# A change to a kernel

A Trainium2 kernel in raw Bass. Each change is traced through the code before it is run; then its result is given, and at the end why.

## The inputs

From the reference program:

~~~python
D_MODEL = 1024
BATCH = 1
SEQ = 256
DEPTH = 2
CHUNK = 64
Q_BLOCK = 128
HEAD_DIM = 64
ATTN_HEADS = D_MODEL // 128
CONV_GROUPS = D_MODEL // 256
HGRN_HEADS = D_MODEL // 256
CONV_WIDTH = 3
ATTN_W = ATTN_HEADS * HEAD_DIM
CONV_C = CONV_GROUPS * HEAD_DIM
HGRN_W = HGRN_HEADS * HEAD_DIM
D_MIX = ATTN_W + CONV_C + HGRN_W
IN_SIZES = (ATTN_W, ATTN_W, ATTN_W, ATTN_HEADS,
            CONV_C, CONV_C, CONV_C,
            HGRN_W, HGRN_W, HGRN_W, HGRN_W)
D_IN = sum(IN_SIZES)
IN_SPLITS = [int(v) for v in np.cumsum(IN_SIZES)[:-1]]
D_FF = (7 * D_MODEL) // 2
N_EXPERTS = 8
TOP_K = 2
N_DENSE = (DEPTH + 1) // 2
N_MOE = DEPTH // 2
EPS = 1e-6
FORGET_BIAS_MEAN = 3.0
MASK_VALUE = -1e30
MASK_LOG_DECAY = -1e4
TINY = 1e-30
GRID_W = 64
A_HEADS = 8
A_KV_HEADS = 2
A_GROUP = A_HEADS // A_KV_HEADS
A_HEAD_DIM = 64
AXIAL_THETA = 10000.0
B_HEADS = 8
B_QK_DIM = 32
B_V_DIM = 2 * B_QK_DIM
B_ROT_DIM = B_QK_DIM // 4
ROPE_THETA = 500000.0
C_HEADS = 8
C_Q_RANK = 384
def setup_inputs(seed=0):
    out = dict(first_inputs(seed))
    for name, value in second_inputs(seed + 1).items():
        if name != "x":
            out[name + "_2"] = value
    return out
def setup_inputs(seed=0):
    import zlib
    import numpy as np
    out = dict(_drawn_inputs(seed))
    spreads = {}
    factors = {'hgrn_lb_logits': 6.948,
     'moe_router_b': 4.407,
     'ln1_g_2': 6.103,
     'a_q_norm_2': 8.0,
     'a_k_norm_2': 8.0,
     'b_lambda_2': 5.302,
     'b_subln_2': 8.0,
     'c_q_norm_2': 8.0,
     'c_kv_norm_2': 8.0,
     'ln2_g_2': 3.248,
     'final_g_2': 2.739}
    for name, (base, spread) in spreads.items():
        noise = np.random.default_rng([zlib.crc32(name.encode()), seed]).standard_normal(out[name].shape)
        drawn = base * np.exp(spread * noise) if base else spread * noise
        out[name] = __import__('jax').numpy.asarray(drawn.astype(out[name].dtype))
    for name, factor in factors.items():
        out[name] = (out[name] * factor).astype(out[name].dtype)
    return out
~~~

## The kernel

This version passes the check below. Parts that the changes do not touch are left out, as marked.

~~~python
import itertools
from contextlib import ExitStack
import numpy as np
import concourse.bass as bass
from concourse import mybir
F32 = mybir.dt.float32
F32R = mybir.dt.float32r
ACT = mybir.ActivationFunctionType
ALU = mybir.AluOpType
AX = mybir.AxisListType.X
P = 128
S = 256
NT = S // P
D = 1024
DK = D // P
# ... lines 16 to 21 stand in the diff
RAW = 4
SPLIT = 3
LEAD = 2
EPS = 1e-6
TINY = 1e-30
LN_CUT = 2.0 ** -60
NEG = -1e30
LEVELS = 8
PB = 4
# ... lines 31 to 37 left out
QW = NOPE + ROT
MIX1 = 17
MIX2 = 37
U_FIRST = 2 * MIX1 + 3 * G1
# ... lines 42 to 46 left out
U_MOE = PER_G * NG
U_SECOND = U_FIRST + U_MOE
U_ALL = U_SECOND + 2 * (MIX2 + 2 * G2)
MOE_ORDER = [0, 1, 2, 3]
# ... lines 51 to 53 left out
V1 = dict(norm_mix=(0, 8), norm_ffn=(8, 16), mix_gain=(16, 24), qg=(24, 25), kg=(25, 26),
          conv=(26, 32), fbias=(32, 40), wf=(40, 104))
V1N = 104
V2 = dict(ln1=(0, 8), ln2=(8, 16), aq=(16, 17), ak=(17, 18), bsub=(18, 19), cq=(19, 22),
# ... lines 58 to 64 stand in the diff
        self.n = 0
    def next(self, k=1):
        self.n += k
        return self.n
class Counts:
    def __init__(self):
        self.of = {}
    def next(self, sem, k=1):
        return self.of.setdefault(sem.name, Count()).next(k)
# ... lines 74 to 82 stand in the diff
        self.then, self.layer, self.wide, self.half_tanh = then, layer, wide, half_tanh
def build(nc, io):
    ctx = ExitStack()
    with ctx:
        def sem(name):
            return ctx.enter_context(nc.semaphore(name))
# ... lines 89 to 101 left out
        flogit_done, flogit_taken, softplus_done, lsf_ready, dcum_done, decay_taken, decay_rest = (
            sem(n) for n in ("flogit_done", "flogit_taken", "softplus_done", "lsf_ready", "dcum_done",
                             "decay_taken", "decay_rest"))
        lb_shifted, lb_ready, rq_gated = sem("lb_shifted"), sem("lb_ready"), sem("rq_gated")
# ... lines 106 to 113 stand in the diff
        rk_turned, rk_ready, cum_done, cum_exped, decayed_ready = (
            sem(n) for n in ("rk_turned", "rk_ready", "cum_done", "cum_exped", "decayed_ready"))
        level_done, level_masked, level_added, cross_done, cross_taken, hgrn_done, hgrn_taken = (
# ... lines 117 to 149 left out
        top = (nc.sbuf_base + 63) // 64 * 64
        def at(name, shape, offset, dtype=F32):
            return nc.alloc_sbuf_tensor_at(name, shape, dtype, offset=offset)
        def rows(shape):
            n = 4
            for x in shape[1:]:
                n *= x
            return (n + 31) // 32 * 32
        class Region:
            def __init__(self, start):
                self.top = start
            def put(self, name, shape, dtype=F32):
                t = at(name, shape, self.top, dtype)
                self.top += rows(shape)
                return t
# ... lines 165 to 175 left out
        v2 = base.put("v2", [P, DEPTH, V2N])
        vx = base.put("vx", [P, 8 + 64 + 8 + 64])
        selT = base.put("selT", [16, DK, P], F32R)
        ident = base.put("ident", [P, P])
# ... lines 180 to 186 left out
        selw = base.put("selw", [P, DK, 16])
# ... lines 188 to 191 left out
        arena = base.top
        c1 = Region(arena)
        v1 = c1.put("v1", [P, DEPTH, V1N])
        PS = ctx.enter_context(nc.psum_tensor("PS", [P, 8, 512], F32))
        def banks(b, n):
            return PS[:, b:b + n, :].rearrange("p b c -> p (b c)")
        def pair(t, i):
            return t[:, 2 * i:2 * i + 2, :].rearrange("p t s -> p (t s)")
        def flat(t):
            return t[:].rearrange("p t s -> p (t s)")
# ... lines 202 to 211 stand in the diff
        yT = c1.put("yT", [P, DK, S])
        rgs = c1.put("rgs", [P, 2, S])
        rw = Region(c1.top)
# ... lines 215 to 221 left out
        rd = Region(rw.top)
# ... lines 223 to 227 left out
        r = Region(rd.top)
        uhi = [r.put("uhi1", [P, DK, S], F32R)]
        ulo = [r.put("ulo1", [P, DK, S], F32R)]
# ... lines 231 to 246 stand in the diff
        ke = rh.put("ke", [P, 2, LEVELS, P])
        kx = rh.put("kx", [P, 2, P])
        assert rh.top <= rd.top + (PB + 2) * rows([P, 4, S])
# ... lines 250 to 252 left out
        ry = Region(rw.top)
        yhi = ry.put("yhi", [P, DK, S], F32R)
        ylo = ry.put("ylo", [P, DK, S], F32R)
        rf = Region(c1.top)
# ... lines 257 to 344 left out
        def fox_heads(l):
            jobs = []
            for t in range(NT):
                for c in range(2):
                    def head(i, c=c):
                        return 4 * c + SLOT[i]
                    def operands(i, t=t, head=head):
                        h = head(i)
                        lo = HD * (h % 2)
                        return (qkT[lo:lo + HD, h // 2, t * P:(t + 1) * P],
# ... lines 355 to 362 stand in the diff
            return jobs
        def axial_heads():
            jobs = []
            for t in range(NT):
                for c in range(2):
                    def operands(i, t=t, c=c):
                        h, lo = 4 * (i // 2) + 2 * c + i % 2, HD * (i // 2)
                        return qa[lo:lo + HD, h % 4, t * P:(t + 1) * P], qa[lo:lo + HD, 4, :]
                    jobs.append(Heads(operands,
                                      value=lambda i, b: va[:, b, i // 2 * HD:(i // 2 + 1) * HD],
                                      place=lambda i: (HD * (i % 2), i // 2),
                                      dst=y2[:, c:4:2, t * P:(t + 1) * P]))
            return jobs
        def four_heads(t, c, operands, value, y_tiles, less=None):
            return Heads(lambda i: operands(4 * c + SLOT[i], t),
                         value=value and (lambda i, b: value(4 * c + SLOT[i], b)),
                         place=lambda i: (HD * (SLOT[i] % 2), SLOT[i] // 2),
                         dst=y2[:, y_tiles + 2 * c:y_tiles + 2 * c + 2, t * P:(t + 1) * P], less=less)
        def diff_heads():
            jobs = []
            for t in range(NT):
                for c in range(2):
                    for part in range(2):
                        def operands(h, t, part=part):
                            lo = HD * (h % 2) + 32 * part
                            return qkb[lo:lo + 32, h // 2, t * P:(t + 1) * P], qkb[lo:lo + 32, 4 + h // 2, :]
                        jobs.append(four_heads(
                            t, c, operands, (lambda h, b: vb[:, b, h * HD:(h + 1) * HD]) if part else None, 4,
                            less=nlam[:, 2:3] if part else None))
# ... lines 392 to 404 left out
        def sync_program(sp):
            def load(s):
                if s >= RAW:
                    sp.wait_ge(lo_ready, s - RAW + 1)
                if U_FIRST <= s < U_SECOND:
                    src = io["wm"][MOE_ORDER[s - U_FIRST]]
                else:
                    src = io["ws"][s if s < U_FIRST else s - U_MOE]
                sp.dma_start(raw[s % RAW][:], src).then_inc(raw_landed[s % RAW], 16)
            load(0)
            sp.dma_start(v1[:], io["v1"]).then_inc(v1_loaded, 16)
            for j in range(DK // 2):
                sp.dma_start(xT[:, 2 * j:2 * j + 2, :], io["xT"][:, 2 * j:2 * j + 2, :]).then_inc(x_loaded[j], 16)
            load(1)
# ... lines 419 to 425 stand in the diff
                load(s)
            sp.wait_ge(expert_added, 4 * NE)
            flag = sp.value_load(overflow[0:1, 0:1], min_val=0, max_val=1)
            with sp.If(flag > 0):
                for r in range(1, ROUNDS):
                    with sp.Fori(0, NE) as e:
                        for i in range(PER_G * GE):
                            n = (r - 1) * U_MOE + i
                            sp.wait_ge(over_used, e * (PER_G * GE) + (n + 1))
                            sp.dma_start(slow_raw[:], io["wm"][bass.ds(e * (PER_G * GE) + i, 1), :, :].rearrange(
                                "a p n -> p (a n)")).then_inc(over_landed, 16)
                sp.wait_ge(over_added, 4 * NE * (ROUNDS - 1))
            for name in TABLES2:
                sp.dma_start(tables[name][:], io[name]).then_inc(tables_loaded, 16)
            for s in range(U_SECOND + RAW, U_ALL):
                load(s)
            for j in range(DK // 2):
                sp.wait_ge(h_scaled, 4 * 4 + j + 1)
                sp.dma_start(io["out"][:, 2 * j:2 * j + 2, :], hT[:, 2 * j:2 * j + 2, :]).then_inc(stored, 16)
            sp.wait_ge(stored, 16 * (DK // 2))
        def scalar_program(act):
# ... lines 447 to 449 left out
            def after(sem, k=1):
                act.wait_ge(sem, C.next(sem, k))
# ... lines 452 to 454 left out
            def split_hi(s):
# ... lines 456 to 458 left out
                act.activation(whi[s % SPLIT][:], raw[s % RAW][:], ACT.Copy).then_inc(hi_ready, 1)
# ... lines 460 to 473 left out
            def split_x(i, j):
                gain = norm_gain(i)
                x_pair(i, j)
                dst, done = (hhi, h_hi) if i % 2 else (uhi[i // 4], u_hi)
# ... lines 478 to 484 left out
            def root(bank, columns=False):
                after(summed)
                if columns:
                    act.activation(rcol[:, 0:NT], PS[:, bank + 1, 0:NT], ACT.Sqrt, bias=epsc[:],
                                   scale=1.0 / D).then_inc(col_rooted, 1)
                act.activation(rstd[:], PS[:, bank, 0:S], ACT.Sqrt, bias=epsc[:], scale=1.0 / D).then_inc(rooted, 1)
            def split_normed():
                for j in range(DK // 2):
                    after(h_scaled)
                    act.activation(hhi[:, 2 * j:2 * j + 2, :], hT[:, 2 * j:2 * j + 2, :], ACT.Copy).then_inc(h_hi, 1)
            def out_of(bank, dst, scale=1.0, func=ACT.Copy, wide=None):
                act.wait_ge(unit_used, take())
                src = PS[:, bank, :] if wide is None else PS[:, bank, :].rearrange("p (t c) -> p t c", t=wide)
                act.activation(dst, src, func, scale=scale).then_inc(drained, 1)
# ... lines 499 to 505 left out
            def take_out(filled):
                if filled:
                    f, used = filled
                    act.wait_ge(unit_used, used)
                    src = PS[:, 7, :] if f.wide is None else PS[:, 7, :].rearrange("p (t c) -> p t c", t=f.wide)
                    if f.half_tanh is not None:
                        act.activation(f.half_tanh, src, ACT.Tanh, scale=0.5)
                    act.activation(f.dst, src, f.func, scale=f.scale).then_inc(drained, 1)
                    C.next(drained)
            def head_square(src, sq):
                act.activation(sq, src, ACT.Square).then_inc(hn_squared, 1)
            def head_root(bank, rows_, scale):
                after(hn_summed)
                act.activation(rs[0:rows_, :], PS[0:rows_, bank, 0:S], ACT.Sqrt, bias=epsc[0:rows_, :],
                               scale=scale).then_inc(hn_rooted, 1)
# ... lines 521 to 525 left out
            def attention(jobs, pbs, pts, fill_every=1, halves=(), early=None, behind=None):
                turned_before, mixed_before = C.now(turned), C.now(mixed)
                turns = list(itertools.accumulate(j.value is not None for j in jobs))
                k = 0
                for n in range(len(jobs) + 2):
# ... lines 531 to 535 left out
                    if n < len(jobs):
                        j, pb, b, w = jobs[n], pbs[n % PB], 2 * (n % 2), jobs[n].keys
                        sp = PS[:, b:b + 2, :].rearrange("p b (h k) -> p b h k", h=2)
                        m, z = stat[:, n % PB, 0:4], stat[:, n % PB, 4:8]
                        if n >= PB:
# ... lines 541 to 548 stand in the diff
                        after(mixed)
                        act.activation(jobs[n - 2].dst, PS[:, 6, 0:2 * P].rearrange("p (t q) -> p t q", t=2),
                                       ACT.Copy).then_inc(mixed_out, 1)
                        C.next(mixed_out)
                    if 1 <= n <= len(jobs) and jobs[n - 1].value:
                        kb = jobs[n - 1].keys // P
                        tp = banks(4, 2).rearrange("p (h b q) -> p h b q", h=4, b=NT)
                        after(turned)
                        if k >= 2:
                            act.wait_ge(mixed, mixed_before + k - 1)
                        act.activation(pts[k % 2][:, :, 0:kb, :], tp[:, :, 0:kb, :], ACT.Copy).then_inc(pt_ready, 1)
# ... lines 560 to 563 left out
            def first_mixer(l):
# ... lines 565 to 584 left out
                act.activation(flat(rk), PS[:, 4, :], ACT.Copy).then_inc(rk_ready, 1)
                cum_exp()
                out_of(7, pair(qkT, 0))
                z, a, e = (ft[:, i, :].rearrange("p (t h) -> p t h", t=NT) for i in range(3))
                after(flogit_taken)
                step(act.activation(a, z, ACT.Abs))
                step(act.activation(e, a, ACT.Exp, scale=-1.0))
                act.activation(a, e, ACT.Ln, bias=1.0).then_inc(softplus_done, 1)
# ... lines 593 to 601 stand in the diff
                out_of(7, vtok[:, :, 0:UC], wide=NT)
                cum_exp()
                head_root(5, 16, 1.0 / HD)
                C.next(hn_applied, 4)
# ... lines 606 to 608 left out
                act.activation(aX.rearrange("p (b s) -> p b s", b=2), PS[:, 0:2, 0:2 * P], ACT.Copy).then_inc(cross_taken, 1)
                out_of(6, flat(cb))
                after(hgrn_done)
                act.activation(pair(yT, 3), PS[:, 5, :], ACT.Copy).then_inc(hgrn_taken, 1)
# ... lines 613 to 620 left out
                def split_y(j):
                    act.activation(yhi[:, 2 * j:2 * j + 2, :], yT[:, 2 * j:2 * j + 2, :], ACT.Copy).then_inc(y_hi, 1)
                attention(fox_heads(l), pb1, pt1, behind=early_norm)
                act.wait_ge(mixed_out, C.now(mixed_out))
# ... lines 625 to 647 left out
            def out_to_router():
# ... lines 649 to 651 left out
                for j in range(DK // 2):
# ... lines 653 to 656 left out
                    act.activation(xg[:, 2 * j, :], xT[:, 2 * j, :], ACT.Copy, scale=gain(2 * j)).then_inc(gained_act, 1)
            def router():
                after(logits_done)
                act.activation(rs[0:NE, :], PS[0:NE, 0, 0:S], ACT.Copy).then_inc(logits_out, 1)
                after(summed)
                act.activation(rcol[:, 0:NT], PS[:, 1, 0:NT], ACT.Sqrt, bias=epsc[:], scale=1.0 / D).then_inc(col_rooted, 1)
# ... lines 663 to 667 left out
                act.activation(ex, ex, ACT.Exp).then_inc(logits_exped, 1)
                token_rows(1)
            def token_rows(t):
                act.activation(rows_hi_T[:, t, :], banks(4 + 2 * t, 2), ACT.Copy, scale=rcol[:, t:t + 1]).then_inc(rows_hi, 1)
            def cum_exp():
                after(cum_done)
                act.activation(qe[:].rearrange("p g l s -> p (g l s)"), banks(0, 4), ACT.Exp).then_inc(cum_exped, 1)
            def swiglu():
                def up(g):
# ... lines 677 to 684 left out
                    act.activation(ahi[i][:], sil[i][:].rearrange("p (t s) -> p t s", t=2), ACT.Copy).then_inc(ff_hi, 1)
# ... lines 686 to 691 left out
            def routed(r):
                for i in range(16):
                    es, k, b = slice(4 * (i // DK), 4 * (i // DK) + 4), i % DK, i % 4 * 2
                    after(gathered_hi)
                    act.activation(xghi[:, es, k, :], PS[:, b, :].rearrange("p (e s) -> p e s", e=4),
                                   ACT.Copy).then_inc(taken_act, 1)
                after(places_turned)
                act.activation(pm[:].rearrange("p e s -> p (e s)"), banks(0, 4), ACT.Copy).then_inc(places_taken, 1)
            def experts():
# ... lines 701 to 709 left out
                def down(n):
                    take()
                    used = take()
                    if n == NG - 1:
                        after(half_out)
                        act.activation(ohi[:, 0:512], PS[:, 0, :], ACT.Copy).then_inc(out_hi, 1)
                        act.wait_ge(unit_used, used)
                        act.activation(ohi[:, 512:], PS[:, 1, :], ACT.Copy).then_inc(out_hi, 1)
                    elif n % GE == GE - 1:
                        act.wait_ge(unit_used, used)
                        act.activation(ohi[:], banks(0, 2), ACT.Copy).then_inc(out_hi, 1)
                def turn():
                    after(moe_turned)
                    act.activation(mahi[:].rearrange("p f s -> p (f s)"), PS[:, 6, :], ACT.Copy).then_inc(moe_hi, 1)
# ... lines 724 to 729 left out
            def over_round(r):
# ... lines 731 to 733 left out
                with act.Fori(0, NE) as e:
                    act.activation(xshi[:].rearrange("p k s -> p (k s)"),
                                   xghi[:, bass.ds(e, 1), :, :].rearrange("p a k s -> p (a k s)").bitcast(F32),
                                   ACT.Copy).then_inc(over_tokens, 1)
                    act.activation(pms[:], pm[:, bass.ds(e, 1), :].rearrange("p a s -> p (a s)").bitcast(F32),
                                   ACT.Copy).then_inc(over_tokens, 1)
                    for g in range(GE):
# ... lines 741 to 744 left out
                        act.activation(mahi[:].rearrange("p f s -> p (f s)"), PS[:, 6, :], ACT.Copy).then_inc(over_hi, 1)
                    act.wait_ge(over_used, e * (PER_G * GE) + ((r - 1) * U_MOE + PER_G * GE + 1))
                    act.activation(ohi[:], banks(0, 2), ACT.Copy).then_inc(over_out_hi, 1)
                    act.wait_ge(over_added, e * 4 + ((r - 1) * NE * 4 + 4))
            def second_mixer(l):
# ... lines 750 to 756 left out
                act.activation(nlam[:, 0:2], nlam[:, 0:2], ACT.Exp).then_inc(lam_exped, 1)
# ... lines 758 to 765 left out
                act.activation(va[:].rearrange("p t c -> p (t c)"), PS[:, 4, 0:S], ACT.Copy).then_inc(va_ready, 1)
# ... lines 767 to 772 left out
                act.wait_ge(mixed_out, C.now(mixed_out))
# ... lines 774 to 788 left out
                for i in range(2):
                    act.wait_ge(unit_used, take())
                    act.activation(qc[0:NOPE, 4 * i:4 * i + 4, :],
                                   banks(2 * i, 2).rearrange("p (h s) -> p h s", s=S)[0:NOPE, :, :], ACT.Copy,
                                   scale=QW ** -0.5).then_inc(drained, 1)
# ... lines 794 to 808 left out
                for jj in range(2):
                    take()
                    for i in range(2):
                        after(merged)
                        act.activation(mhi[:, 4 * jj + 2 * i:4 * jj + 2 * i + 2, :],
                                       mg[:, 4 * jj + 2 * i:4 * jj + 2 * i + 2, :], ACT.Copy,
                                       scale=0.5).then_inc(merged_hi, 1)
                take()
                out_to_x(5 + 2 * l)
            def relu_ffn(l):
                def up(g):
# ... lines 820 to 824 left out
                    act.activation(bhi[i][:], rl[i][:].rearrange("p (t s) -> p t s", t=2), ACT.Copy).then_inc(ff_hi, 1)
# ... lines 826 to 862 left out
        def vector_program(dve):
# ... lines 864 to 866 left out
            def after(sem, k=1):
                dve.wait_ge(sem, C.next(sem, k))
# ... lines 869 to 880 left out
            def split_x(i, j):
                gain = norm_gain(i)
                hi, lo, taken, done = (hhi, hlo, h_hi, h_ready) if i % 2 else (uhi[i // 4], ulo[i // 4], u_hi, u_ready)
# ... lines 884 to 891 left out
            def presum_out():
                dve.tensor_tensor(hT[:, 0, :], hT[:, 0, :], hT[:, 1, :], ALU.add).then_inc(presummed, 1)
# ... lines 894 to 952 left out
            def rope(buf, nt, n, which, tmp):
# ... lines 954 to 962 left out
                dve.tensor_tensor(buf, buf, tmp, ALU.add).then_inc(rope_done, 1)
                C.next(rope_done)
            def rope_c(dst, src, turned_src, tmp, scale):
# ... lines 966 to 972 left out
                dve.tensor_tensor(dst, dst, tmp, ALU.add).then_inc(rope_done, 1)
                C.next(rope_done)
            def gate(n, jj, i, bank):
                dst = pair(mg, 2 * jj + i)
                dve.scalar_tensor_tensor(out=gs[i][:] if n else dst, in0=pair(sg, 4 * n + 2 * jj + i), scalar=1.0,
                                         in1=PS[:, bank, :], op0=ALU.add, op1=ALU.mult).then_inc(gated, 1)
# ... lines 979 to 986 left out
            def attention(jobs, pbs, fill_every=1, halves=(), early=None, behind=None):
                turned_before = C.now(turned)
                turns = list(itertools.accumulate(j.value is not None for j in jobs))
                C.next(turned, turns[-1])
                for n in range(len(jobs) + 2):
                    if n < len(jobs):
                        j, pb, b, w = jobs[n], pbs[n % PB], 2 * (n % 2), jobs[n].keys
# ... lines 994 to 1012 stand in the diff
                        used = take()
                    if early and n > len(jobs):
                        early()
                    if n < len(jobs):
                        after(exped)
                        step(dve.reciprocal(z, z))
                        for i in range(4):
                            ins = dve.tensor_scalar(pb[:, i, 0:w], pb[:, i, 0:w], z[:, i:i + 1], None, ALU.mult)
                        if j.less is not None:
                            step(ins)
                            first = pbs[(n - 1) % PB]
                            ins = dve.scalar_tensor_tensor(out=first[:], in0=pb[:], scalar=j.less, in1=first[:],
                                                           op0=ALU.mult, op1=ALU.add)
                        ins.then_inc(probs_ready, 1)
                        C.next(probs_ready)
                        if j.value is None:
                            dve.wait_ge(probs_ready, C.now(probs_ready))
# ... lines 1030 to 1037 left out
            def short_conv(l):
# ... lines 1039 to 1047 left out
                dve.tensor_tensor(pair(yT, 2), flat(cb), flat(cy), ALU.mult).then_inc(conv_ready, 1)
            def levels(t, vs):
                for v in vs:
                    b = v % 2 * 2
                    after(level_done)
                    mask = lmask[:, v, :].unsqueeze(1).unsqueeze(1).to_broadcast([P, 2, 2, P])
                    dst = aT[:, t, :] if v == 0 else am
# ... lines 1055 to 1058 left out
                    if v:
                        dve.tensor_tensor(aT[:, t, :], aT[:, t, :], am[:], ALU.add).then_inc(level_added, 1)
# ... lines 1061 to 1069 left out
            def first_mixer(l):
                take()
                inverse(True)
                normed(2 * l, True)
                used = take()
                dve.wait_ge(unit_used, used)
                scaled(7, flat(rq)).then_inc(rows_taken, 1)
# ... lines 1077 to 1082 stand in the diff
                after(z_sigmoid)
                if l:
                    over = lambda x: x[:].unsqueeze(1).to_broadcast([P, NT, S])
                    after(lb_ready)
                    step(dve.tensor_scalar(om[:], lb[:], -1.0, 1.0, ALU.mult, ALU.add))
                    step(dve.tensor_tensor(lf[:], lf[:], over(om), ALU.mult))
                    step(dve.tensor_tensor(lf[:], lf[:], over(lb), ALU.add))
# ... lines 1090 to 1096 left out
                dve.tensor_tensor(lf[:], lf[:], lf2[:], ALU.add).then_inc(decays_ready, 1)
# ... lines 1098 to 1101 left out
                fb = vec1(l, "fbias").unsqueeze(1).to_broadcast([P, NT, NH])
                after(flogit_done)
                dve.tensor_tensor(z, PS[:, 5, 0:NT * NH].rearrange("p (t h) -> p t h", t=NT), fb,
                                  ALU.add).then_inc(flogit_taken, 1)
                drain()
                levels(0, (0, 1, 2))
                after(softplus_done)
                dve.scalar_tensor_tensor(out=lsf[:], in0=z, scalar=0.0, in1=a, op0=ALU.min,
                                         op1=ALU.subtract).then_inc(lsf_ready, 1)
# ... lines 1111 to 1118 stand in the diff
                drain()
                dve.wait_ge(decayed_ready, C.now(decayed_ready))
                step(dve.tensor_copy(kx[:], ke[:, :, LEVELS - 1, :]))
# ... lines 1122 to 1162 left out
            def add_to_x(j):
                out = pair(xT, j)
                dve.tensor_tensor(out, out, PS[:, j, :], ALU.add).then_inc(x_added, 1)
# ... lines 1166 to 1245 left out
            def router():
# ... lines 1247 to 1257 left out
                dve.tensor_tensor(ex, lg, m.unsqueeze(2).to_broadcast([P, NT, NE]), ALU.subtract).then_inc(logits_less, 1)
# ... lines 1259 to 1273 left out
            def gating():
# ... lines 1275 to 1279 left out
                dve.tensor_tensor(ex, ex, m.unsqueeze(2).to_broadcast([P, NT, NE]), ALU.mult).then_inc(gates_ready, 1)
            def routed(r):
                sl = small[:, 416:432] if r else slots
                if r:
                    dve.tensor_scalar(sl, slots, float(-P * r), None, ALU.add).then_inc(slots_shifted, 1)
                    after(slots_shifted)
                def place(es):
# ... lines 1287 to 1507 left out
        def tensor_program(pe):
# ... lines 1509 to 1513 left out
            def after(sem, k=1):
                pe.wait_ge(sem, C.next(sem, k))
            def empty(b, n, sem):
                emptied[b:b + n] = [(sem, C.next(sem))] * n
            def claim(b, n=1):
                for sem, value in dict.fromkeys(x for x in emptied[b:b + n] if x):
                    pe.wait_ge(sem, value)
                emptied[b:b + n] = [None] * n
            def mm(out, a, b, start, stop):
                return pe.matmul(out, a, b, start=start, stop=stop, skip_group_check=True)
# ... lines 1524 to 1648 left out
            def attention(jobs, pbs, pts, fill_every=1, halves=(), behind=None):
                before = C.now(probs_ready)
                C.next(probs_ready, len(jobs))
                turns = weighs = 0
                for n in range(len(jobs) + 2):
                    if n < len(jobs):
                        j, b, w = jobs[n], 2 * (n % 2), jobs[n].keys
                        sp = PS[:, b:b + 2, :].rearrange("p b (h k) -> p b h k", h=2)
                        claim(b, 2)
                        for i in (0, 2, 1, 3):
# ... lines 1659 to 1673 stand in the diff
                        claim(6)
                        after(pt_ready)
                        low, high = (sorted((i for i in range(4) if j.place(i)[0] == lo), key=lambda i: j.place(i)[1])
                                     for lo in (0, HD))
                        for two in zip(low, high):
                            for b in range(j.keys // P):
                                for i in two:
                                    lo, col = j.place(i)
                                    ins = mm(PS[lo:lo + HD, 6, col * P:(col + 1) * P], j.value(i, b), pt[:, i, b, :],
                                             b == 0, b == j.keys // P - 1)
                        ins.then_inc(mixed, 1)
# ... lines 1685 to 1694 left out
                    if 1 <= n <= len(jobs) and jobs[n - 1].value:
# ... lines 1696 to 1699 left out
                        pe.wait_ge(probs_ready, before + n)
# ... lines 1701 to 1703 left out
                        ins.then_inc(turned, 1)
# ... lines 1705 to 1708 left out
            def forget_logits(l):
                wf = vec1(l, "wf").rearrange("p (k h) -> p k h", k=DK)
                claim(5)
                pe.wait_ge(h_scaled, C.now(h_scaled))
                for t in range(NT):
                    for k in range(DK):
                        ins = mm(PS[:, 5, t * NH:(t + 1) * NH], hT[:, k, t * P:(t + 1) * P], wf[:, k, :],
                                 k == 0, k == DK - 1)
# ... lines 1717 to 1732 stand in the diff
                after(decays_ready)
                kp = PS[:, 4, :].rearrange("p (g s) -> p g s", g=2)
                for g in range(2):
                    for t in range(NT):
                        ins = pe.transpose(kp[:, g, t * P:(t + 1) * P], rkt[:, t, g * P:(g + 1) * P], ident[:])
                ins.then_inc(rk_turned, 1)
                empty(4, 1, rk_ready)
            def decay_sums(t):
                claim(0, 4)
# ... lines 1742 to 1747 left out
            def levels(t, vs):
                for v in vs:
# ... lines 1750 to 1753 left out
                    for h in range(4):
                        lo, g = HD * (h % 2), h // 2
# ... lines 1756 to 1761 left out
            def across():
                claim(0, 2)
                for h in range(4):
                    lo, g = HD * (h % 2), h // 2
# ... lines 1766 to 1769 left out
            def recurrence_out():
# ... lines 1771 to 1773 left out
                for h in range(4):
                    lo = HD * (h % 2)
# ... lines 1776 to 2171 left out
            block.tensor(tensor_program)
def constants():
    f = np.float32
# ... lines 2175 to 2182 stand in the diff
        n = 1 << v
        mid = tt // (2 * n) * (2 * n) + n - 1
        m = np.where(tt > mid, (s > mid) & (s <= tt), (s > tt) & (s <= mid))
        bsum[:, :, v, :] = m[:, None, :]
        lmask[:, v, :] = (s // (2 * n) == tt // (2 * n)) & (s // n % 2 == 0) & (tt // n % 2 == 1)
    bsum[:, 0, LEVELS - 1, :] = s > tt
    bsum[:, 1, LEVELS - 1, :] = s <= tt
    lmask[:, LEVELS - 1, :] = s == tt
    c["bsum"], c["lmask"] = bsum.reshape(P, NT, -1), lmask
# ... lines 2192 to 2204 left out
    row, col = angles(pos // 64, 32, 10000.0), angles(pos % 64, 32, 10000.0)
    spans = dict(A=(P, [(a + o, g) for a in (0, 64) for o, g in ((0, row), (32, col))]),
                 B=(P, [(a, angles(pos, 8, 500000.0)) for a in range(0, P, 32)]),
                 C=(96, [(64, angles(pos, 32, 10000.0))]))
    for which, (n, sp) in spans.items():
        c["cos" + which], c["sin" + which], c["rot" + which] = rotary(n, sp)
    turn = c.pop("rotC").sum(0)[NOPE:QW, None]
    c["sinC"] = np.concatenate([c["sinC"], turn * c["sinC"][NOPE:QW]])
    sel_c = np.zeros((P, 5, 16), f)
    sel_c[:, 0:3, 0] = 1 / 384
# ... lines 2215 to 2221 stand in the diff
    selw = np.zeros((P, DK, 16), f)
    for k in range(DK):
        selw[np.arange(P), k, 2 * k + half] = 1
    c["selw"] = selw
    c["selT"] = np.ascontiguousarray(selw.transpose(2, 1, 0))
# ... lines 2227 to 2239 left out
def pack(inp):
# ... lines 2241 to 2264 left out
        both = [h * QW + d for h in range(NH) for d in [*range(QW), *range(QW - ROT // 2, QW), *range(NOPE, QW - ROT // 2)]]
# ... lines 2266 to 2279 left out
    two = lambda v: np.concatenate([v, v])[:, None]
# ... lines 2281 to 2288 left out
    v2 = []
# ... lines 2290 to 2302 left out
def kernel(**inputs):
# ... lines 2304 to 2307 left out
    io = {k: nc.dram_tensor(f"in_{k}", a.shape, F32, kind="ExternalInput").ap() for k, a in arrays.items()}
    io["out"] = nc.dram_tensor("out_T", (P, DK, S), F32, kind="ExternalOutput").ap()
# ... lines 2310 to 2313 left out
~~~

## The check

Each version is built for the chip and then run in the instruction-level simulator with its race detector on. The run must end, and the outputs must be finite and agree with the reference within bounds. A version can fail by a data race, a semaphore race, a deadlock, NaN or inf, wrong values, a read of memory that it has not written, or a refusal by the build. The simulator fills memory that was never written with NaN and refuses most reads of bytes that still belong to an earlier tile.

## Change 1, to the kernel above

~~~diff
--- before.py
+++ after.py
@@ -16,6 +16,8 @@
 DEPTH = 2
 HD = 64
 NH = 8
+LOW = 64
+ND = LOW + NH
 SLOT = [0, 2, 1, 3]
 UNIT = 2048
 UC = UNIT // DK
@@ -58,7 +60,7 @@
           ckv=(22, 24), lam=(24, 152), lam_init=(152, 153))
 V2N = 153
 LAMBDA_INIT = [0.8 - 0.6 * float(np.exp(-0.3 * l)) for l in range(DEPTH)]
-TABLES1 = ("tri", "cmask", "bsum", "lmask", "onehot", "lbw")
+TABLES1 = ("tri", "future", "bsum", "lmask", "onehot", "lbw")
 TABLES2 = ("cosA", "sinA", "rotA", "cosB", "sinB", "rotB", "cosC", "sinC", "selC", "selCT")
 class Count:
     def __init__(self):
@@ -74,9 +76,9 @@
     def now(self, sem):
         return self.of.setdefault(sem.name, Count()).n
 class Heads:
-    def __init__(self, pair, value, place, dst, keys=S, bias=None, decay=None, less=None):
+    def __init__(self, pair, value, place, dst, keys=S, decay=None, less=None):
         self.pair, self.value, self.place, self.dst = pair, value, place, dst
-        self.keys, self.bias, self.decay, self.less = keys, bias, decay, less
+        self.keys, self.decay, self.less = keys, decay, less
 class Projection:
     def __init__(self, dst, tokens=False, scale=1.0, func=ACT.Copy, then=None, layer=None, wide=None, half_tanh=None):
         self.dst, self.tokens, self.scale, self.func = dst, tokens, scale, func
@@ -106,8 +108,8 @@
         hn_squared, hn_summed, hn_rooted, hn_inverse, hn_spread, hn_applied = (
             sem(n) for n in ("hn_squared", "hn_summed", "hn_rooted", "hn_inverse", "hn_spread",
                              "hn_applied"))
-        scored, biased, max_ready, exped, probs_ready, turned, pt_ready, mixed, mixed_out = (
-            sem(n) for n in ("scored", "biased", "max_ready", "exped", "probs_ready", "turned", "pt_ready",
+        scored, max_ready, exped, probs_ready, turned, pt_ready, mixed, mixed_out = (
+            sem(n) for n in ("scored", "max_ready", "exped", "probs_ready", "turned", "pt_ready",
                              "mixed", "mixed_out"))
         conv_ready, z_sigmoid, f_clipped, f_logged, decays_ready = (
             sem(n) for n in ("conv_ready", "z_sigmoid", "f_clipped", "f_logged", "decays_ready"))
@@ -202,10 +204,11 @@
         iota = c1.put("iota", [P, P])
         at_moe = c1.top
         tri = c1.put("tri", [P, NT, S])
-        cmask = c1.put("cmask", [P, NT, S])
+        future = c1.put("future", [P, 2, P], F32R)
+        ident_r = c1.put("ident_r", [P, P], F32R)
         bsum = c1.put("bsum", [P, NT, LEVELS * P])
         lmask = c1.put("lmask", [P, LEVELS, P])
-        onehot = c1.put("onehot", [NH, NH, P], F32R)
+        onehot = c1.put("onehot", [ND, NH, P], F32R)
         lbw = c1.put("lbw", [P, DEPTH, S])
         lb = c1.put("lb", [P, S])
         om = c1.put("om", [P, S])
@@ -231,16 +234,15 @@
         ra = Region(rd.top)
         pb1 = [ra.put(f"pb1{i}", [P, 4, S]) for i in range(PB)]
         pt1 = [ra.put(f"pt1{i}", [P, 4, NT, P]) for i in range(2)]
-        r = Region(ra.top)
+        r = Region(ra.top - rows([P, P]))
         selT_in = r.put("selT_in", [16, DK, P])
-        onehot_in = r.put("onehot_in", [NH, NH, P])
+        onehot_in = r.put("onehot_in", [ND, NH, P])
+        future_in = r.put("future_in", [P, P])
         qkT = ra.put("qkT", [P, 8, S])
-        assert r.top <= ra.top
+        assert r.top <= ra.top, (r.top, ra.top)
         vtok = ra.put("vtok", [P, NT, 512])
-        nd_hi = ra.put("nd_hi", [NH, S], F32R)
-        nd_lo = ra.put("nd_lo", [NH, S], F32R)
+        nd = ra.put("nd", [ND, S], F32R)
         lsf = ra.put("lsf", [P, NT, NH])
-        dq = ra.put("dq", [P, NT, NH])
         ft = ra.put("ft", [P, 3, NT * NH])
         rh = Region(rd.top)
         qe = rh.put("qe", [P, 2, LEVELS, P])
@@ -355,8 +357,7 @@
                                 qkT[lo:lo + HD, 4 + h // 2, 0:(t + 1) * P])
                     jobs.append(Heads(
                         operands, keys=(t + 1) * P,
-                        decay=lambda i, nd, t=t, head=head: (onehot[:, head(i), :], nd[:, 0:(t + 1) * P]),
-                        bias=lambda i, t=t, head=head: (dq[:, t, head(i):head(i) + 1], cmask[:, t, 0:(t + 1) * P]),
+                        decay=lambda i, t=t, head=head: (onehot[:, head(i), :], nd[:, 0:(t + 1) * P]),
                         value=lambda i, b, head=head: vtok[:, b, head(i) * HD:(head(i) + 1) * HD],
                         place=lambda i: (HD * (SLOT[i] % 2), SLOT[i] // 2),
                         dst=yT[:, 2 * c:2 * c + 2, t * P:(t + 1) * P]))
@@ -419,7 +420,7 @@
             load(2)
             load(3)
             for name, t in (("selT", selT_in), ("onehot", onehot_in), ("lbw", lbw), ("ident", ident), ("bsum", bsum),
-                            ("lmask", lmask), ("selw", selw), ("tri", tri), ("cmask", cmask), ("v2", v2), ("vx", vx),
+                            ("lmask", lmask), ("selw", selw), ("tri", tri), ("future", future_in), ("v2", v2), ("vx", vx),
                             ("iota", iota)):
                 sp.dma_start(t[:], io[name]).then_inc(small_loaded, 16)
             for s in range(4, U_SECOND + RAW):
@@ -541,8 +542,7 @@
                             act.wait_ge(turned, turned_before + turns[n - PB + (jobs[n - PB].value is None)])
                         after(max_ready)
                         for i in range(4):
-                            src = pb[:, i, 0:w] if j.bias else sp[:, i // 2, i % 2, 0:w]
-                            ins = act.activation(pb[:, i, 0:w], src, ACT.Exp, bias=m[:, i:i + 1],
+                            ins = act.activation(pb[:, i, 0:w], sp[:, i // 2, i % 2, 0:w], ACT.Exp, bias=m[:, i:i + 1],
                                                  accum_out=z[:, i:i + 1])
                         ins.then_inc(exped, 1)
                     if n >= 2 and jobs[n - 2].value:
@@ -593,9 +593,7 @@
                 out_of(6, pair(qkT, 1))
                 out_of(7, pair(qkT, 2))
                 after(dcum_done)
-                act.activation(dq[:], PS[:, 5, 0:NT * NH].rearrange("p (t h) -> p t h", t=NT),
-                               ACT.Copy).then_inc(decay_taken, 1)
-                act.activation(nd_hi[:], PS[0:NH, 4, 0:S], ACT.Copy, scale=-1.0).then_inc(decay_taken, 1)
+                act.activation(nd[0:NH, :], PS[0:NH, 4, 0:S], ACT.Copy, scale=-1.0).then_inc(decay_taken, 1)
                 out_of(6, pair(qkT, 3))
                 act.wait_ge(drained, C.now(drained))
                 head_square(qkT[:], hT[:])
@@ -994,19 +992,8 @@
                         sp = PS[:, b:b + 2, :].rearrange("p b (h k) -> p b h k", h=2)
                         m, z = stat[:, n % PB, 0:4], stat[:, n % PB, 4:8]
                         after(scored)
-                        if j.bias:
-                            if n >= PB:
-                                dve.wait_ge(turned, turned_before + turns[n - PB])
-                            for i in range(4):
-                                col, mask = j.bias(i)
-                                ins = dve.scalar_tensor_tensor(out=pb[:, i, 0:w], in0=sp[:, i // 2, i % 2, 0:w],
-                                                               scalar=col, in1=mask, op0=ALU.add, op1=ALU.add)
-                            ins.then_inc(biased, 1)
-                            after(biased)
-                            dve.tensor_reduce(m, pb[:, :, 0:w], AX, ALU.max, negate=True).then_inc(max_ready, 1)
-                        else:
-                            dve.tensor_reduce(m.rearrange("p (b h) -> p b h", b=2), sp[:, :, :, 0:w], AX, ALU.max,
-                                              negate=True).then_inc(max_ready, 1)
+                        dve.tensor_reduce(m.rearrange("p (b h) -> p b h", b=2), sp[:, :, :, 0:w], AX, ALU.max,
+                                          negate=True).then_inc(max_ready, 1)
                     if n % fill_every == 0:
                         fill()
                     if n < len(halves) and halves[n][2] == 0:
@@ -1077,6 +1064,9 @@
                 if l == 0:
                     after(small_loaded, 16 * 12)
                     dve.tensor_copy(selT[:], selT_in[:])
+                    dve.tensor_copy(future[:], future_in[:].unsqueeze(1).to_broadcast([P, 2, P]))
+                    dve.tensor_copy(ident_r[:], ident[:])
+                    dve.memset(nd[:].bitcast(F32), 0.0)
                     dve.tensor_copy(onehot[:], onehot_in[:]).then_inc(selectors_cast, 1)
                     after(selectors_cast)
                     dve.tensor_tensor(lb[:], lbw[:, 1, :], lbw[:, 0, :], ALU.subtract).then_inc(lb_shifted, 1)
@@ -1111,8 +1101,9 @@
                 drain()
                 levels(0, (3, 4, 5))
                 drain()
-                after(decay_taken, 2)
-                dve.scalar_tensor_tensor(out=nd_lo[:], in0=PS[0:NH, 4, 0:S], scalar=-1.0, in1=nd_hi[:].bitcast(F32),
+                after(decay_taken)
+                dve.scalar_tensor_tensor(out=nd[LOW:ND, :], in0=PS[0:NH, 4, 0:S], scalar=-1.0,
+                                         in1=nd[0:NH, :].bitcast(F32),
                                          op0=ALU.mult, op1=ALU.subtract).then_inc(decay_rest, 1)
                 step(dve.tensor_scalar(qs1[:], vec1(l, "qg"), HD ** -0.5, None, ALU.mult))
                 levels(0, (6, 7))
@@ -1659,15 +1650,11 @@
                             ins = mm(sp[:, i // 2, i % 2, 0:w], *j.pair(i), i % 2 == 0, j.decay is None)
                         if j.decay:
                             for i in range(4):
-                                out = sp[:, i // 2, i % 2, 0:w]
-                                mm(out, *j.decay(i, nd_hi), False, False)
-                                ins = mm(out, *j.decay(i, nd_lo), False, True)
+                                mm(sp[:, i // 2, i % 2, 0:w], *j.decay(i), False, False)
+                            for i in range(2):
+                                ins = mm(sp[:, i, :, w - P:w], ident_r[:], future[:], False, True)
                         ins.then_inc(scored, 1)
-                        if j.bias:
-                            empty(b, 2, biased)
-                            C.next(exped)
-                        else:
-                            empty(b, 2, exped)
+                        empty(b, 2, exped)
                     if n >= 2 and jobs[n - 2].value:
                         j, pt = jobs[n - 2], pts[weighs % 2]
                         weighs += 1
@@ -1717,16 +1704,11 @@
                 ins.then_inc(flogit_done, 1)
                 empty(5, 1, flogit_taken)
             def forget_sums():
-                claim(4, 2)
+                claim(4)
                 after(lsf_ready)
-                for t in range(NT):
-                    for b in range(t + 1):
-                        mm(PS[:, 5, t * NH:(t + 1) * NH], tri[:, b, t * P:(t + 1) * P], lsf[:, b, :], b == 0, b == t)
                 for b in range(NT):
                     ins = mm(PS[0:NH, 4, 0:S], lsf[:, b, :], tri[:, b, :], b == 0, b == NT - 1)
                 ins.then_inc(dcum_done, 1)
-                empty(5, 1, decay_taken)
-                C.next(decay_taken)
                 empty(4, 1, decay_rest)
             def keys_turned():
                 claim(4)
@@ -2175,8 +2157,8 @@
     s, t = np.arange(P)[:, None], np.arange(S)[None, :]
     c = {}
     c["tri"] = np.stack([(s + b * P <= t) for b in range(NT)], 1).astype(f)
-    c["cmask"] = np.stack([np.where(t <= s + b * P, 0.0, NEG) for b in range(NT)], 1).astype(f)
     tt = np.arange(P)[None, :]
+    c["future"] = np.where(tt <= s, 0.0, NEG).astype(f)
     bsum = np.zeros((P, NT, LEVELS, P), f)
     lmask = np.zeros((P, LEVELS, P), f)
     for v in range(LEVELS - 1):
@@ -2215,7 +2197,10 @@
     sel_c[:, 3:5, 1] = 1 / 256
     c["selC"] = sel_c
     c["selCT"] = np.ascontiguousarray((sel_c != 0).astype(f).transpose(2, 1, 0))
-    c["onehot"] = np.repeat(np.eye(NH, dtype=f)[:, :, None], P, 2)
+    onehot = np.zeros((ND, NH, P), f)
+    for lo in (0, LOW):
+        onehot[lo:lo + NH] = np.eye(NH, dtype=f)[:, :, None]
+    c["onehot"] = onehot
     c["ident"] = np.eye(P, dtype=f)
     c["iota"] = np.broadcast_to(np.arange(1, P + 1, dtype=f), (P, P)).copy()
     half = np.arange(P) // HD
~~~

### Trace

1. The hunks in order:
   - Constants: `LOW = 64`, `ND = 72`.
   - `TABLES1`: `future` replaces `cmask`.
   - `Heads`: loses `bias`.
   - Semaphores: `biased` goes.
   - SBUF in `c1`: `future` and `ident_r` (F32R) replace `cmask`; `onehot` gets 72 rows.
   - SBUF in the work area: the staging region starts 512 bytes lower and gains `future_in`; one `nd` replaces `nd_hi`/`nd_lo`; `dq` goes.
   - `fox_heads`: decay operand uses `nd`, no bias.
   - SP: loads `future_in`.
   - ACT: exp reads PSUM directly; one decay copy instead of two.
   - DVE: the bias branch goes; three setup writes are added; the low part goes to `nd[64:72]`.
   - PE: one decay matmul per head, a mask matmul per bank, `empty(b, 2, exped)`; the bank 5 sums go.
   - Host: tables `future`, `onehot`.

2. Staging space. `ra` holds four `pb1` of 4096 bytes and two `pt1` of 4096, so `ra.top` is rd+24576. `r` starts at rd+24064. `selT_in` takes 4096, `onehot_in` 4096, `future_in` 512, ending at rd+32768. `qkT` is 8·256·4 = 8192 bytes and ends at rd+32768 too. `assert r.top <= ra.top` holds with equality.

3. Does the lowered start hit another buffer? `uhi1`/`ulo1` end at rd+16384. `qe`, `ke`, `kx` end at 8192+8192+1024 = rd+17408. The tail of `pt1[1]` is shared, and it is first written inside attention, long after the casts. `qkT` is written by ACT after `cum_exp()`, which waits on `cum_done`; that chain runs through `decays_ready`, which DVE raises after the casts. Closed.

4. In `c1`, `cmask` was 2048 bytes. `future` is 1024 and `ident_r` 512, and `onehot` keeps 4096 per partition. The region shrinks.

5. Load count. The SP tuple names selT, onehot, lbw, ident, bsum, lmask, selw, tri, future, v2, vx, iota: twelve. DVE waits `after(small_loaded, 16 * 12)`, the full count, before reading `future_in` and `ident`. `onehot_in` and the DRAM table are both [72, 8, 128].

6. Who writes all 72 rows of `nd`? ACT writes 0:8 and DVE writes 64:72. Rows 8:64 come from `dve.memset(nd[:].bitcast(F32), 0.0)` in layer 0. Is the memset ahead of ACT's write? ACT waits `dcum_done`; PE raises it after `lsf_ready`, which DVE raises after the memset and after its wait on `selectors_cast`. Ordered.

7. The memset is skipped in layer 1. Do rows 8:64 matter then? `nd` is at rd+36864, and `rf` starts at `c1.top`, so the feed-forward may overwrite those rows; its layout is left out. The onehot rows 8:64 are zero on the host, so any finite leftover contributes 0. NaN or inf would hurt, and so would bytes that by then belong to another tile, whose read the simulator may refuse; the bytes were written at least once. No printed line puts NaN there.

8. Is the low-part instruction legal? `in0` is PSUM partitions 0:8 and `in1` is `nd[0:8]`: one PSUM input, one SBUF input, output at partition 64, a quadrant start. The Trainium skill's Vector engine page limits differing quadrants for two SBUF inputs; here there is one. The PSUM page says that one PSUM tensor input is the most, which holds. `after(decay_taken)` orders it behind ACT's copy. The memset's F32 view into an F32R tensor is a question for the builder; the Trainium skill does not say.

9. Decay counters. ACT raises `decay_taken` once per layer, and DVE waits 1 then 2. PE used to consume two; it consumes none now. Bank 4 is released by `decay_rest`, raised after both reads. Bank 5 keeps `flogit_taken` in `emptied` for whoever claims it next. PE reads `nd` in `scored`; `keys_turned` and later users claim bank 4 on `decay_rest`, as with the former `nd_lo`; the exact call order is left out.

10. Score accumulation, t=0, w=128. The order is i=0 (bank b, start), i=2 (bank b+1, start), i=1, i=3 without start. The PSUM page of the Trainium skill says a start clears the bits of the whole bank, so i=1 and i=3 overwrite and set their bits. The decay matmuls add over K=72. Then `sp[:, i, :, 0:128]`, shape [128,2,128], gets `ident_r` times `future`, also [128,2,128]. With t=1, w=256 the mask lands on columns 128:256 of both heads, the diagonal block.

11. Columns 0:128 at t=1 never see `stop=True`. Does that matter? The same page says the last-matmul flag has no observable effect on hardware, and `mm` passes `skip_group_check=True`. Closed as far as printed.

12. Row tiles: `SLOT` gives heads 0 and 2 (rows 0:64) to bank b, and heads 1 and 3 (rows 64:128) to b+1. The later matmuls use 72 and 128 rows, overlapping both halves of the array, and PE matmuls start and complete in order.

13. Values. `future[s, tt]` is 0 for tt<=s, with s the query partition, so the mask is causal. Dropping `dq` removes a per-query constant, which softmax cancels. The max is taken over masked scores, so exp arguments are at most about 0; masked ones are near -1e30 and give 0. High plus low F32R parts keep the decay precision.

14. The removed DVE block carried a `turned` wait protecting `pb`. Now ACT is first writer of `pb`, and its line `act.wait_ge(turned, turned_before + turns[n - PB ...])` stands. `fox_heads` makes four jobs and `PB` is 4, so n=4 is no job here: that wait is never reached and no `pb` is reused within the call. DVE's normalisation follows `exped`. For n<4, `pb1` lies over `qe`/`ke`; ACT waits `max_ready`, behind `scored`, so earlier PE and DVE readers are finished.

15. PSUM banks. n=0 uses banks 0-1, n=1 uses 2-3, n=2 claims 0-1 on `exped` of job 0, after DVE's reduce and ACT's four reads. `empty` itself calls `C.next(exped)` once per job, matching one increment per job. `stat` has `PB` = 4 slots for the four jobs, so none is rewritten by a later job of this call. No cycle: PE at n=2 needs exp of 0, which needs only `scored` 0.

16. No fault follows from the printed lines. The riskiest access is the K=72 matmul over `nd` rows 8:64, closed by the memset and the zero onehot rows. What remains is the builder's view of an F32 memset under an F32R operand, and the unseen feed-forward layout. A pass is the forecast.

Verdict before the run: it passes the check (chance of passing: 77 in 100).

### Result

The version passed the check. It also gave the right result on a Trainium2 chip.

## Why change 1 passed

A near version failed with a data race:

~~~text
PsumBankConflict: PSUM bank conflict (core 0): PE WRITE(PS) and the earlier PE WRITE(PS) both use PSUM bank 1, partitions 0-31, and nothing orders them: the earlier instruction is PE instruction #669 and engine PE is only synchronized with PE instructions through #605. PSUM collision: two Tensor Engine matmuls from different row tiles (stationary operands at SBUF partitions 64 and 0, tiling mode 64x128) write the same PSUM bank quadrant (partitions 0-127 and 0-127) without ordering. The PE array runs different row tiles of one tiling mode concurrently; on trn2 this is NRT error 1004 (PSUM_COLLISION) at 4 or more fp32 columns per matmul and silently wrong sums at 1-2 columns.
[cut]
~~~

From that version to this one:

~~~diff
--- before.py
+++ after.py
@@ -17,5 +17,5 @@
 HD = 64
 NH = 8
-LOW = 32
+LOW = 64
 ND = LOW + NH
 SLOT = [0, 2, 1, 3]
~~~

Bank `b + 1` was the weak place. `SLOT = [0, 2, 1, 3]` sends heads 1 and 3 of each four there, and their `lo = HD * (h % 2)` is 64, so those score matmuls contract over partitions 64 to 127. The decay matmul starts at partition 0 and writes the same bank, with no semaphore between them on PE.

The line that keeps it right is `LOW = 64`: `ND = LOW + NH` is 72, more than 64 rows, so the decay matmul needs a full-height tile that shares rows with both score tiles.

With `LOW = 32`, `ND` is 40, which fits a 64-row tile at partition 0. That run's message names PSUM bank 1, stationary operands at partitions 64 and 0, and tiling mode 64x128. The pair is likely a score matmul of an odd head and a decay matmul in the same bank; of the operands the message names only the written one, `PS`.

The rule is in the message and on the PSUM page of the Trainium skill: different row tiles of one mode must not write one bank quadrant unordered. Before the change `onehot` had 8 rows, so the decay tile was likely of another mode than the 64-row score tiles; no run printed shows this.

The trace in hindsight. The forecast was right. Step 12 decided it: it found heads 1 and 3 on rows 64:128 in bank `b+1` and the decay matmul on 72 rows, "overlapping both halves of the array". It never asked what fewer than 65 rows would do, and step 16 ranked rows 8:64 of `nd` above this place. One clause of step 9 does not hold: it has `keys_turned` claim bank 4 on `decay_rest`, but ACT copies bank 4 into `rk` and raises `rk_ready` before `softplus_done`, which `lsf_ready` and so `forget_sums` wait for, so within a layer `keys_turned` must run before `forget_sums`. The pass shows that no harm came of it. Steps 3, 7 and 9 rested partly on left-out lines. The pass settles that the build accepts the F32 memset under `nd`, and that no NaN came from its rows 8:64.

To carry over. When a matmul's contraction height changes and it accumulates into a bank that 64-row matmuls at partition 64 also write, check which row tile the new height takes: 40 rows at partition 0 raced with them, 72 rows did not.
